# A change to a kernel

A Trainium2 kernel in Tile for eight cores. Each change is traced through the code before it is run; then its result is given, and at the end why.

## The inputs

From the reference program:

~~~python
D_MODEL = 1024
BATCH = 1
SEQ = 512
DEPTH = 2
DEC_BATCH = 1
DEC_SEQ = 512
PAST_LEN = 128
N_META = 16
GRID_W = 64
Q_BLOCK = 128
RMS_EPS = 1e-6
ROPE_THETA = 10000.0
MLA_HEADS = 4
MLA_Q_RANK = 384
MLA_KV_RANK = 256
MLA_NOPE = 128
MLA_ROPE = 64
MLA_V = 128
MLA_QK = MLA_NOPE + MLA_ROPE
CONV_DIM = D_MODEL // 2
CONV_WIDTH = 3
IN0_SPLITS = (MLA_Q_RANK, MLA_KV_RANK, MLA_ROPE, CONV_DIM, CONV_DIM, CONV_DIM)
IN0_DIM = MLA_Q_RANK + MLA_KV_RANK + MLA_ROPE + 3 * CONV_DIM
MIX0_DIM = MLA_HEADS * MLA_V + CONV_DIM
GQA_Q_HEADS = 8
GQA_KV_HEADS = 2
GQA_GROUP = GQA_Q_HEADS // GQA_KV_HEADS
GQA_HEAD_DIM = 128
AXIAL_DIM = GQA_HEAD_DIM // 2
IN1_DIM = (GQA_Q_HEADS + 2 * GQA_KV_HEADS) * GQA_HEAD_DIM
MIX1_DIM = GQA_Q_HEADS * GQA_HEAD_DIM
FFN_HIDDEN = ((8 * D_MODEL + 3 * 256 - 1) // (3 * 256)) * 256
N_EVEN = (DEPTH + 1) // 2
N_ODD = DEPTH // 2
kernel_name = 'hybrid_mla_conv_gqa_axial_encoder'
_drawn_inputs = setup_float32
def setup_float32(seed: int = 0) -> dict:
    key = jax.random.key(0)
    ks = jax.random.split(key, 22)
    def dense(k, shape, fan_in):
        return jax.random.normal(k, shape, jnp.float32) * fan_in ** -0.5
    def gain(k, shape):
        return 1.0 + 0.02 * jax.random.normal(k, shape, jnp.float32)
    return {
        'x_prompt': jax.random.normal(ks[0], (BATCH, SEQ, D_MODEL), jnp.float32),
        'x_sample': jax.random.normal(ks[1], (DEC_BATCH, DEC_SEQ, D_MODEL), jnp.float32),
        'meta_tokens': jax.random.normal(ks[2], (N_META, D_MODEL), jnp.float32),
        'mix_norm_g': gain(ks[3], (DEPTH, D_MODEL)),
        'ffn_norm_g': gain(ks[4], (DEPTH, D_MODEL)),
        'mla_w_in': dense(ks[5], (N_EVEN, D_MODEL, IN0_DIM), D_MODEL),
        'mla_q_a_g': gain(ks[6], (N_EVEN, MLA_Q_RANK)),
        'mla_kv_a_g': gain(ks[7], (N_EVEN, MLA_KV_RANK)),
        'mla_w_uq': dense(ks[8], (N_EVEN, MLA_Q_RANK, MLA_HEADS * MLA_QK), MLA_Q_RANK),
        'mla_w_ukv': dense(ks[9], (N_EVEN, MLA_KV_RANK, MLA_HEADS * (MLA_NOPE + MLA_V)), MLA_KV_RANK),
        'mla_q_g': gain(ks[10], (N_EVEN, MLA_QK)),
        'mla_k_g': gain(ks[11], (N_EVEN, MLA_QK)),
        'conv_w': dense(ks[12], (N_EVEN, CONV_WIDTH, CONV_DIM), CONV_WIDTH),
        'even_w_out': dense(ks[13], (N_EVEN, MIX0_DIM, D_MODEL), MIX0_DIM),
        'gqa_w_qkv': dense(ks[14], (N_ODD, D_MODEL, IN1_DIM), D_MODEL),
        'gqa_q_g': gain(ks[15], (N_ODD, GQA_HEAD_DIM)),
        'gqa_k_g': gain(ks[16], (N_ODD, GQA_HEAD_DIM)),
        'odd_w_out': dense(ks[17], (N_ODD, MIX1_DIM, D_MODEL), MIX1_DIM),
        'ffn_w1': dense(ks[18], (DEPTH, D_MODEL, FFN_HIDDEN), D_MODEL),
        'ffn_w3': dense(ks[19], (DEPTH, D_MODEL, FFN_HIDDEN), D_MODEL),
        'ffn_w2': dense(ks[20], (DEPTH, FFN_HIDDEN, D_MODEL), FFN_HIDDEN),
    }
def setup_float32(seed=0):
    import zlib
    import numpy as np
    out = dict(_drawn_inputs(seed))
    spreads = {}
    factors = {'ffn_norm_g': 3.177,
     'mla_q_a_g': 8.0,
     'mla_kv_a_g': 8.0,
     'mla_q_g': 8.0,
     'mla_k_g': 8.0,
     'gqa_q_g': 24.251,
     'gqa_k_g': 23.796}
    for name, (base, spread) in spreads.items():
        noise = np.random.default_rng([zlib.crc32(name.encode()), seed]).standard_normal(out[name].shape)
        drawn = base * np.exp(spread * noise) if base else spread * noise
        out[name] = jnp.asarray(drawn.astype(out[name].dtype))
    for name, factor in factors.items():
        out[name] = (out[name] * factor).astype(out[name].dtype)
    return out
def setup_inputs():
    return {k: jnp.asarray(v).astype(jnp.bfloat16) for k, v in setup_float32(0).items()}
~~~

## The kernel

This version passes the check below. Parts that the changes do not touch are left out, as marked.

~~~python
import numpy as np
import ml_dtypes
from concourse import mybir, bass
from concourse.libnrt import PhysicalAddress, get_dma_mask_from_physical, logical_to_physical_core_id
BF = mybir.dt.bfloat16
F16 = mybir.dt.float16
F32 = mybir.dt.float32
ACT = mybir.ActivationFunctionType
ALU = mybir.AluOpType
AX = mybir.AxisListType
POOL = mybir.EngineType.Pool
EPS = 1e-6
SQ = 0.25
NW = 9
GROUP = [list(range(8))]
ALL = ("core_a", "core_b", "hbm")
def input_shard_spec():
    return {
        "x_prompt": (None, ALL, None),
        "x_sample": (None, ALL, None),
        "meta_tokens": (ALL, None),
        "ffn_w1": (None, None, "hbm"),
        "ffn_w3": (None, None, "hbm"),
        "ffn_w2": (None, "hbm", None),
    }
def _tables():
    def freqs(dim):
        return (np.float32(10000.0) ** (-np.arange(0, dim, 2, dtype=np.float32) / np.float32(dim))).astype(np.float32)
# ... lines 29 to 44 left out
def _consts():
    ident = np.eye(128, dtype=np.float32)
    perm = np.zeros((128, 128), np.float32)
    for i in range(128):
        perm[(i // 64) * 64 + (i % 64 + 32) % 64, i] = 1.0
    return np.concatenate([ident, perm], axis=1)
def pair_send(tc, cc, out_ap, in_ap, sem):
    n = 0
    for arm in tc.SwitchCoreId([POOL], n=128):
        ph = logical_to_physical_core_id(arm.logical ^ 1, 0, trn_type="TRN2")
        pa = PhysicalAddress.from_phys(ph)
        mask = get_dma_mask_from_physical(arm.pa.phys, ph)
        n = bin(mask).count("1")
        cc.remote_dma(out_ap, in_ap, remote_sem=sem, pid=pa.pnc, routing_id=pa.rid, dma_engine_mask=mask)
    return n
def root_send(tc, cc, out, in_ap, sem):
    n = 0
    for arm in tc.SwitchCoreId([POOL], n=128):
        r = arm.logical % 8
        ph = logical_to_physical_core_id(arm.logical - r, 0, trn_type="TRN2")
        pa = PhysicalAddress.from_phys(ph)
        mask = get_dma_mask_from_physical(arm.pa.phys, ph)
        if arm.logical < 8:
            n += bin(mask).count("1")
        cc.remote_dma(out[:, r, :], in_ap, remote_sem=sem, pid=pa.pnc, routing_id=pa.rid, dma_engine_mask=mask)
    return n
def kernel(tc, ins, outs):
    nc = tc.nc
    with (
        tc.sbuf_pool(name="one", bufs=1) as one,
        tc.sbuf_pool(name="wp", bufs=1) as wp,
        tc.sbuf_pool(name="tmp", bufs=2) as tmp,
        tc.psum_pool(name="ps", bufs=1) as ps,
    ):
        Kernel(tc, nc, ins, outs, one, wp, tmp, ps).run()
class Kernel:
    def __init__(self, tc, nc, ins, outs, one, wp, tmp, ps):
        self.tc, self.nc, self.ins, self.outs = tc, nc, ins, outs
        self.one, self.wp, self.tmp, self.ps = one, wp, tmp, ps
        self.wdma = []
        self.depth, self.hold = 3, None
        self.flip = 0
    def T(self, name, shape, dt, tag=None, bufs=1):
        return self.one.tile(shape, dt, name=name, tag=tag or name, bufs=bufs)
    def B(self, shape, dt, name):
        return self.tmp.tile(shape, dt, name=name, tag="big", bufs=8)
    def S2(self, dt=F32):
        return self.ps.tile([128, 2, 512 if dt == F32 else 1024], dt, name="pS", tag="S", bufs=2)
    def M(self, dt=F32):
        return self.ps.tile([128, 512 if dt == F32 else 1024], dt, name="pM", tag="M", bufs=4)
    def paced(self, ins):
        self.wdma.append(ins)
        if self.hold is not None:
            self.tc.add_manual_dep(
# ... lines 99 to 104 left out
        if len(self.wdma) > self.depth:
            self.tc.add_manual_dep(
# ... lines 107 to 109 left out
    def wload(self, name, src, k, width, tag="wc", parts=4):
        bufs = NW if tag == "wc" else 1
        t = self.wp.tile([128, k, width], BF, name=name, tag=tag, bufs=bufs)
        step = (k + parts - 1) // parts
        for a in range(0, k, step):
            b = min(k, a + step)
            self.paced(self.nc.sync.dma_start(out=t[:, a:b, :], in_=src[:, a:b, :]))
        return t
    def wcols(self, name, w2d, c0, c1, **kw):
        v = w2d.rearrange("(k p) n -> p k n", p=128)
        return self.wload(name, v[:, :, c0:c1], w2d.shape[0] // 128, c1 - c0, **kw)
    def load_ffn13(self, l, parts=(0, 1, 2)):
        w1, w3 = self.ins["ffn_w1"][l], self.ins["ffn_w3"][l]
        if parts[0] == 0:
            self.w1, self.w3 = [], []
        for i in parts:
            a, b = ((0, 512), (512, 1024), (1024, 1408))[i]
            self.w1.append(self.wcols(f"w1_{l}_{i}", w1, a, b))
            self.w3.append(self.wcols(f"w3_{l}_{i}", w3, a, b))
    def load_ffn2(self, l):
        v = self.ins["ffn_w2"][l].rearrange("(k p) n -> p k n", p=128)
        self.w2 = [self.wload(f"w2_{l}_{i}", v[:, a:b, :], b - a, 1024) for i, (a, b) in enumerate([(0, 4), (4, 8), (8, 11)])]
    def rstd(self, out, ss, n, eps=EPS, mul=1.0):
        self.nc.scalar.activation(out, ss, ACT.Ln, bias=eps / mul ** 2, scale=1.0 / n / mul ** 2)
        self.nc.scalar.activation(out, out, ACT.Exp, scale=-0.5)
    def mm(self, out, lhsT, rhs, start, stop):
        return self.nc.tensor.matmul(out, lhsT, rhs, start=bool(start), stop=bool(stop))
    def warm(self, n):
        p = self.M()
        for _ in range(n):
            self.mm(p[:], self.ones[:], self.fill[:], True, True)
    def run(self):
        nc, tc, ins = self.nc, self.tc, self.ins
        T, B, S2, M, mm = self.T, self.B, self.S2, self.M, self.mm
        V, A, G = nc.vector, nc.scalar, nc.gpsimd
        x01 = T("x01", [66, 2, 1024], BF, "hres", 2)
        xs = [x01[:, s, :] for s in range(2)]
        ident_b = T("identb", [128, 128], BF)
        c16 = T("c16", [128, 256], F16)
        cb = nc.inline_tensor(np.eye(128, dtype=np.float32).astype(ml_dtypes.bfloat16), name="cident")
        cf = nc.inline_tensor(_consts().astype(np.float16), name="cperm")
        ct = nc.inline_tensor(_tables(), name="ctab")
        rows0, rowsA, rowsB = T("rows0", [16, 128], BF), T("rowsA", [9, 128], BF), T("rowsB", [30, 128], BF)
        nc.sync.dma_start(out=xs[0][0:64, :], in_=ins["x_prompt"][0])
        nc.scalar.dma_start(out=ident_b[:], in_=cb[:, :])
# ... lines 155 to 164 left out
        wconv = [self.wcols(f"wconv{i}", win, 704 + 512 * i, 1216 + 512 * i) for i in (1, 2, 0)]
        self.depth = 3
        wout0 = [self.wcols(f"wo0_{i}", ins["even_w_out"][0], 512 * i, 512 * i + 512) for i in range(2)]
        self.load_ffn13(0)
        self.load_ffn2(0)
        nc.gpsimd.dma_start(out=rowsA[0:3, :], in_=ins["mla_q_a_g"].rearrange("o (k p) -> (o k) p", p=128))
        nc.gpsimd.dma_start(out=rowsA[3:5, :], in_=ins["mla_kv_a_g"].rearrange("o (k p) -> (o k) p", p=128))
        for i, nm in enumerate(["mla_q_g", "mla_k_g"]):
            nc.gpsimd.dma_start(out=rowsA[5 + 2 * i:6 + 2 * i, :], in_=ins[nm][:, 0:128])
            nc.gpsimd.dma_start(out=rowsA[6 + 2 * i:7 + 2 * i, :].rearrange("o (j c) -> o j c", j=2),
                                in_=ins[nm][:, 128:192].unsqueeze(1).to_broadcast([1, 2, 64]))
        nc.gpsimd.dma_start(out=c16[:], in_=cf[:, :])
        pid_g = nc.gpsimd.partition_id()
        tab = T("tab", [128, 4, 66], F32)
        nc.gpsimd.dma_start(out=tab[:].rearrange("p a b -> p (a b)"), in_=ct[bass.ds(pid_g, 1), :, :].rearrange("o p f -> (o p) f"))
        nc.gpsimd.dma_start(out=rowsB[0:16, :], in_=ins["ffn_norm_g"].rearrange("l (k p) -> (l k) p", p=128))
        nc.gpsimd.dma_start(out=rowsB[16:28, :], in_=ins["conv_w"].rearrange("o j (k p) -> (o j k) p", p=128))
        nc.gpsimd.dma_start(out=rowsB[28:29, :], in_=ins["gqa_q_g"][:, :])
        nc.gpsimd.dma_start(out=rowsB[29:30, :], in_=ins["gqa_k_g"][:, :])
        ones = self.ones = T("ones", [128, 128], BF)
        self.fill = T("fill", [128, 512], BF)
        V.memset(ones[:], 1.0)
        V.memset(self.fill[:], 0.0)
        omask = T("omask", [128, 2, 128], BF)
        V.memset(omask[:], 0.0)
        for i in range(2):
            V.memset(omask[64 * i:64 * i + 64, i, :], 1.0)
        eone = T("eone", [128, 128], BF)
        V.memset(eone[:], 1.5)
        self.ident = c16[:, 0:128]
        perm = c16[:, 128:256]
        self.pbuf = [T(f"pbuf{i}", [128, 640], F16) for i in range(3)]
        self.vk = T("vk", [128, 5, 128], F16)
        for t in self.pbuf:
            G.memset(t[:, 528:640], 0.0)
        G.memset(self.vk[:, 4, :], 0.0)
        sndA = T("sndA", [128, 3, 8, 66], F16, "snd1")
        sndB = T("sndB", [64, 2, 8, 66], F16, "snd2")
        rcvA = T("rcvA", [128, 3, 8, 66], F16)
        rcvB = T("rcvB", [128, 2, 8, 66], F16)
        G.memset(rcvB[64:128], 0.0)
        esnd = T("esnd", [128, 32], F32)
        ercv = T("ercv", [128, 8, 32], F32)
        orcv0 = T("orcv0", [128, 8, 66], F16)
        kvrcv = T("kvrcv", [128, 2, 8, 66], F16)
        qrcv = [T(f"qrcv{i}", [128, 8, 64], F16) for i in range(2)]
        orcv1 = [T(f"orcv1_{i}", [128, 8, 64], F16) for i in range(2)]
        hrcv = [T("hrcv0", [128, 8, 132], F16), T("hrcv1", [128, 8, 128], F16)]
        rrcv = [T("rrcv0", [128, 132], F32), T("rrcv1", [128, 128], F32)]
        prcv0 = [T(f"prcv0_{i}", [128, 4, 132], F16) for i in range(2)]
        cuts = [(0, 512), (512, 768), (768, 1024)]
        prcv1 = [T(f"prcv1_{i}", [128, b - a], F16) for i, (a, b) in enumerate(cuts)]
        frcv = [T(f"frcv{i}", [128, 8, b - a], BF) for i, (a, b) in enumerate(cuts)]
        shared = [rcvA, rcvB, ercv, orcv0, kvrcv, *qrcv, *orcv1, *hrcv, *rrcv, *prcv0, *prcv1, *frcv]
        def bc(ap, n):
            return ap.unsqueeze(1).to_broadcast([ap.shape[0], n, ap.shape[-1]])
        def cols(ap, n):
            return ap.rearrange("p (a c) -> p a c", c=n)
        hT = T("hT", [128, 8, 132], F32, "hres", 2)
        hTs = hT[:].rearrange("p k (s c) -> p k s c", s=2)
        with tc.collective(replica_groups=GROUP, shared_outs=[t[:] for t in shared], sems=24) as cc:
            sem = iter(cc.sems)
            def a2a(dst, src, pat):
                s = next(sem)
                i = cc.remote_dma_broadcast_einops(dst, src, remote_sem=s, rearrange=pat)
                return lambda: cc.wait_inc(s, i, acquire=[dst])
            wp = M()
            xp = [M(BF)[:].rearrange("p (k c) -> p k c", k=8) for s in range(2)]
            gp0 = M(BF)
            with tc.manual_schedule(engines={mybir.EngineType.PE}):
                for i, n in enumerate((6, 0, 5)):
                    for _ in range(n):
                        mm(wp[:], ones[:], self.fill[:], True, True)
                    if i < 2:
                        for k in range(8):
                            nc.tensor.transpose(xp[i][:, k, 0:66], xs[i][:, 128 * k:128 * k + 128], ident_b[0:66, 0:66])
                    if i == 0:
                        nc.tensor.transpose(gp0[:, 0:16], rows0[:], ident_b[0:16, 0:16])
            gt0 = T("gt0", [128, 16], F32)
            V.tensor_copy(gt0[:], gp0[:, 0:16])
            hi0 = T("hi0", [128, 8, 132], F16, "hn", 3)
            lo0 = T("lo0", [128, 8, 132], F16, "hn", 3)
            sq0 = B([128, 8, 132], BF, "sq0")
            hi0s, lo0s, sq0s = (t[:].rearrange("p k (s c) -> p k s c", s=2) for t in (hi0, lo0, sq0))
            g0b = gt0[:, 0:8].unsqueeze(2).to_broadcast([128, 8, 66])
            with tc.manual_schedule(engines={mybir.EngineType.DVE, mybir.EngineType.Activation}):
                for s in range(2):
                    for h in (slice(0, 4), slice(4, 8)):
                        V.tensor_tensor(hi0s[:, h, s, :], xp[s][:, h, 0:66], g0b[:, h, :], op=ALU.mult)
                    A.copy(hTs[:, :, s, :], xp[s][:, :, 0:66])
                for h in range(2):
                    A.activation(sq0[:, 4 * h:4 * h + 4, :], hT[:, 4 * h:4 * h + 4, :], ACT.Square)
                f0 = [B([128, 4, 132], F32, f"f0{h}") for h in range(2)]
                for h in range(2):
                    k = slice(4 * h, 4 * h + 4)
                    for c in ((slice(0, 66), slice(66, 132)) if h == 0 else (slice(0, 132),)):
                        V.tensor_tensor(f0[h][:, :, c], hT[:, k, c], gt0[:, k].unsqueeze(2).to_broadcast([128, 4, c.stop - c.start]), op=ALU.mult)
                        V.tensor_tensor(lo0[:, k, c], f0[h][:, :, c], hi0[:, k, c], op=ALU.subtract)
            def latent(dst, w, i, m, hx, j, last=2):
                for k in range(8):
                    mm(dst, w[:, k, 128 * i:128 * i + m], hx[:, k, :], i == 0 and j == 0 and k == 0, i == last and j == 1 and k == 7)
            lk, lq = M(), M()
            gA, gB = T("gA", [128, 9], F32), T("gB", [128, 30], F32)
            r0 = T("r0", [128, 132], F32)
            r02 = B([128, 132], F32, "r02")
            cqs = B([128, 3, 132], F32, "cqs")
            sqc = B([128, 3, 132], BF, "sqc")
            cks = B([128, 2, 132], F32, "cks")
            sqk = B([128, 2, 132], BF, "sqk")
            krt = B([64, 132], F32, "krt")
            wq_h = wuq[:].rearrange("p k (h e) -> p k h e", h=4)
            wkv_h = wukv[:].rearrange("p k (h e) -> p k h e", h=4)
            wqr = T("wqr", [128, 3, 4, 64], BF)
            G.tensor_copy(wqr[:], wq_h[:, :, :, 128:192])
            wqr2 = wqr[:].rearrange("p k h e -> p k (h e)")
            cu = T("cu", [128, 4, 2, 70], F16)
            gb = T("gb", [128, 4, 132], F32)
            gcs = T("gcs", [128, 4, 132], F32, "al1")
            krs = T("krs", [128, 132], F16)
            krg = T("krg", [128, 132], F16)
            for t in (krs, krg):
                G.memset(t[64:128, :], 0.0)
            krow = T("krow", [128, 128], F16)
            G.memset(krow[:], 1.0)
            G.memset(krow[64:65, :], 2.0 ** -10)
            G.memset(cu[:], 0.0)
            pair = lambda t: t[:].rearrange("p (b t) c -> p b (t c)", b=2)
            flat = lambda t, i: t[:, i].rearrange("p r c -> p (r c)")
            nb = lambda ap: ap.rearrange("p (a c) -> p a c", a=2)
            def split(src, nt, g0, name):
                gb = gA[:, g0:g0 + nt].unsqueeze(2).to_broadcast([128, nt, 132])
                hi, lo = T(f"lhi{name}", [128, nt, 132], F16), T(f"llo{name}", [128, nt, 132], F16)
                fg = B([128, nt, 132], F32, "fg")
                V.tensor_tensor(hi[:], src, gb, op=ALU.mult)
                V.tensor_tensor(fg[:], src, gb, op=ALU.mult)
                V.tensor_tensor(lo[:], fg[:], hi[:], op=ALU.subtract)
                return hi, lo
            def up(dst, w, parts, nk):
                n = 0
                for part in parts:
                    for k in range(nk):
                        mm(dst, w(k), part[:, k, :], n == 0, n == len(parts) * nk - 1)
                        n += 1
            def conv(part, z, t):
                for k in range(8):
                    mm(z[:, 132 * (t % 2):132 * (t % 2) + 132], wconv[part][:, k, 128 * t:128 * t + 128], hi0[:, k, :], k == 0, k == 7)
            E = mybir.EngineType
            with tc.manual_schedule(engines={E.PE, E.DVE, E.Activation}):
                for k in range(8):
                    for i in range(3):
                        mm(lq[:, 132 * i:132 * i + 132], wlq[:, k, 128 * i:128 * i + 128], hi0[:, k, :], i == 0 and k == 0, False)
                ssx = M()
                for k in range(8):
                    if k == 4:
                        for kk in range(8):
                            mm(ssx[:, 0:132], ones[:], sq0[:, kk, :], kk == 0, kk == 7)
                        self.rstd(r0[:], ssx[:, 0:132], 1024)
                    for i in range(3):
                        mm(lq[:, 132 * i:132 * i + 132], wlq[:, k, 128 * i:128 * i + 128], lo0[:, k, :], False, i == 2 and k == 7)
                gpA = M(BF)
                nc.tensor.transpose(gpA[:, 0:9], rowsA[:], ident_b[0:9, 0:9])
                A.copy(gA[:], gpA[:, 0:9])
                V.tensor_tensor(cqs[:], cols(lq[:, 0:396], 132), bc(r0[:], 3), op=ALU.mult)
                A.activation(sqc[:], cqs[:], ACT.Square)
                qh = T("lhiq", [128, 3, 132], F16)
                V.tensor_tensor(qh[:], cqs[:], gA[:, 0:3].unsqueeze(2).to_broadcast([128, 3, 132]), op=ALU.mult)
                for j, hx in enumerate((hi0, lo0)):
                    for i in (0, 2, 1):
                        m = 128 if i < 2 else 64
                        latent(lk[0:m, 132 * i:132 * i + 132], wlk, i, m, hx, j, 1)
                V.tensor_tensor(cks[:], cols(lk[:, 0:264], 132), bc(r0[:], 2), op=ALU.mult)
                A.activation(sqk[:], cks[:], ACT.Square)
                V.tensor_tensor(krt[:], lk[0:64, 264:396], r0[0:64, :], op=ALU.mult)
                khl = split(cks[:], 2, 3, "k")
                for t in range(3):
                    mm(ssx[:, 132:264], ones[:], sqc[:, t, :], t == 0, t == 2)
                eq = T("eq", [128, 132], BF)
                qrs, qrg = T("qrs", [128, 264], F16), T("qrg", [128, 264], F16)
                rk, sv, wk = (B([128, 132], F32, nm) for nm in ("rk", "sv", "wk"))
                rotk = T("rotk", [64, 132], F32)
                rot = T("rotq", [128, 264], F32, "al3")
                t2, t2k = B([128, 264], F32, "t2"), B([64, 132], F32, "t2k")
                sqn, sqkn = B([128, 2, 264], F16, "sqn"), B([128, 2, 264], F16, "sqkn")
                rq, rkn = B([128, 2, 264], F32, "rq"), B([128, 2, 264], F32, "rkn")
                gpB = M(BF)
                qn, kn = [M()], [M()]
                qn.append(M())
                kn.append(M())
                qp = S2()
                def nope(raw, w, parts, nk, pr):
                    for h in (2 * pr, 2 * pr + 1):
                        up(raw[pr][:, 132 * (h % 2):132 * (h % 2) + 132], lambda k: w[:, k, h, 0:128], parts, nk)
                for pr in range(2):
                    up(qp[:, 0, 132 * pr:132 * pr + 132], lambda k: wqr2[:, k, 128 * pr:128 * pr + 128], (qh,), 3)
                nope(qn, wq_h, (qh,), 3, 0)
                for t in range(2):
                    mm(ssx[:, 264:396], ones[:], sqk[:, t, :], t == 0, t == 1)
                nope(qn, wq_h, (qh,), 3, 1)
                nc.tensor.transpose(gpB[:, 0:30], rowsB[:], ident_b[0:30, 0:30])
                A.activation(qrg[:], qp[:, 0, 0:264], ACT.Copy, scale=gA[:, 6:7])
                A.activation(rk[:], ssx[:, 264:396], ACT.Ln, bias=EPS, scale=1.0 / 256)
                A.activation(wk[:], ssx[:, 264:396], ACT.Copy, bias=EPS * SQ * SQ, scale=SQ * SQ / 256)
                A.activation(eq[:], ssx[:, 132:264], ACT.Copy, scale=EPS / 384 * SQ * SQ, bias=0.0)
                A.activation(krs[64:65, :], ssx[64:65, 264:396], ACT.Copy, scale=192 * EPS / 256 * SQ * SQ * 2.0 ** 10, bias=0.0)
                A.activation(qrs[:], qp[:, 0, 0:264], ACT.Square, scale=SQ)
                A.activation(sqn[:, 0], qn[0][:, 0:264], ACT.Square, scale=SQ)
                A.copy(gB[:], gpB[:, 0:30])
                A.activation(sqn[:, 1], qn[1][:, 0:264], ACT.Square, scale=SQ)
                A.activation(sv[:], rk[:], ACT.Exp, scale=0.5)
                A.activation(rk[:], rk[:], ACT.Exp, scale=-0.5)
                G.tensor_scalar(krg[0:64, :], krt[:], gA[0:64, 8:9], None, op0=ALU.mult)
                kr2 = B([64, 132], F32, "kr2")
                G.tensor_tensor(kr2[:], krt[:], krt[:], op=ALU.mult)
                G.tensor_tensor(krs[0:64, :], kr2[:], wk[0:64, :], op=ALU.mult)
                mm(qp[:, 1, 264:396], perm, krg[:], True, False)
                mm(qp[:, 1, 0:264], perm, qrg[:], False, True)
                V.tensor_tensor(cols(t2k[:], 66), cols(qp[0:64, 1, 264:396], 66), bc(tab[0:64, 1, :], 2), op=ALU.mult)
                V.tensor_tensor(cols(t2[:], 66), cols(qp[:, 1, 0:264], 66), bc(tab[:, 1, :], 4), op=ALU.mult)
                G.tensor_tensor(cols(rotk[:], 66), cols(krg[0:64, :], 66), bc(tab[0:64, 0, :], 2), op=ALU.mult)
                G.tensor_tensor(cols(rot[:], 66), cols(qrg[:], 66), bc(tab[:, 0, :], 4), op=ALU.mult)
                G.tensor_tensor(rotk[:], rotk[:], t2k[:], op=ALU.add)
                G.tensor_tensor(rotk[:], rotk[:], sv[0:64, :], op=ALU.mult)
                V.tensor_tensor(rot[:], rot[:], t2[:], op=ALU.add)
                G.tensor_tensor(r02[:], r0[:], r0[:], op=ALU.mult)
                nope(kn, wkv_h, khl, 2, 0)
                nope(kn, wkv_h, khl, 2, 1)
                for pr in range(2):
                    A.activation(sqkn[:, pr], kn[pr][:, 0:264], ACT.Square, scale=SQ)
                ssq = S2()
                for pr in range(2):
                    for hh in range(2):
                        c = slice(132 * hh, 132 * hh + 132)
                        mm(ssq[:, pr, c], ones[:], sqn[:, pr, c], True, False)
                        mm(ssq[:, pr, c], omask[:, hh, :], qrs[:, 132 * pr:132 * pr + 132], False, False)
                        mm(ssq[:, pr, c], eone[:], eq[:], False, True)
                A.activation(rq[:], ssq[:, :, 0:264], ACT.Ln, bias=EPS * EPS * 192, scale=1.0 / (SQ * SQ))
                ssk = S2()
                for pr in range(2):
                    for hh in range(2):
                        c = slice(132 * hh, 132 * hh + 132)
                        mm(ssk[:, pr, c], ones[:], sqkn[:, pr, c], True, False)
                        mm(ssk[:, pr, c], krow[:], krs[:], False, True)
                A.activation(rkn[:], ssk[:, :, 0:264], ACT.Ln, bias=EPS * EPS, scale=1.0 / (192 * SQ * SQ))
                A.activation(rq[:], rq[:], ACT.Exp, scale=-0.5)
                A.activation(rkn[:], rkn[:], ACT.Exp, scale=-0.5)
                vn = S2()
                for h in range(4):
                    up(vn[:, h // 2, 132 * (h % 2):132 * (h % 2) + 132], lambda k: wkv_h[:, k, h, 128:256], khl[:1], 2)
                for pr in range(2):
                    c = slice(264 * pr, 264 * pr + 264)
                    V.scalar_tensor_tensor(flat(sndA, 0)[:, c], qn[pr][:, 0:264], gA[:, 5:6], rq[:, pr, :], op0=ALU.mult, op1=ALU.mult)
                sBq = sndB[:, 0].rearrange("p (pr hh s) c -> p pr hh (s c)", pr=2, hh=2)
                for hh in range(2):
                    q = slice(64 * hh, 64 * hh + 64)
                    (G, V)[hh].tensor_tensor(sBq[:, :, hh, :], nb(rot[q, :]), rq[q, :, 132 * hh:132 * hh + 132], op=ALU.mult)
                for pr in range(2):
                    c = slice(264 * pr, 264 * pr + 264)
                    V.scalar_tensor_tensor(flat(sndA, 1)[:, c], kn[pr][:, 0:264], gA[:, 7:8], rkn[:, pr, :], op0=ALU.mult, op1=ALU.mult)
                    G.tensor_tensor(cols(flat(sndB, 1)[:, c], 132), bc(rotk[:], 2), cols(rkn[0:64, pr, :], 132), op=ALU.mult)
                V.tensor_tensor(flat(sndA, 2).rearrange("p (b h c) -> p b h c", b=2, h=2), vn[:, :, 0:264].rearrange("p b (h c) -> p b h c", h=2),
                                rk[:].unsqueeze(1).unsqueeze(1).to_broadcast([128, 2, 2, 132]), op=ALU.mult)
                gw = T("gw", [128, 12], F32)
                V.tensor_copy(gw[:], gB[:, 16:28])
                wB = a2a(rcvB[0:64], sndB[:], "R p f S c -> S p f R c")
                wA = a2a(rcvA[:, 0:2], sndA[:, 0:2], "R p f S c -> S p f R c")
                wV = a2a(rcvA[:, 2], sndA[:, 2], "R p S c -> S p R c")
                z0 = S2()
                for t in range(4):
                    conv(0, z0[:, t // 2], t)
                V.tensor_tensor(gcs[:].rearrange("p (b t) c -> p b t c", b=2), z0[:, :, 0:264].rearrange("p b (t c) -> p b t c", t=2),
                                r02[:].unsqueeze(1).unsqueeze(1).to_broadcast([128, 2, 2, 132]), op=ALU.mult)
                z1 = [M(), M()]
                for b in range(2):
                    for t in (2 * b, 2 * b + 1):
                        conv(1, z1[b], t)
                    c4 = cu[:, 2 * b:2 * b + 2]
                    z4 = z1[b][:, 0:264].rearrange("p (t s c) -> p t s c", t=2, s=2)
                    g4 = gcs[:, 2 * b:2 * b + 2, :].rearrange("p t (s c) -> p t s c", s=2)
                    V.tensor_tensor(c4[:, :, :, 1:65], z4[:, :, :, 0:64], g4[:, :, :, 0:64], op=ALU.mult)
                    V.tensor_tensor(c4[:, :, :, 67:69], z4[:, :, :, 64:66], g4[:, :, :, 64:66], op=ALU.mult)
            dg01 = T("dg01", [128, 2, 4, 128], BF, "al0")
            dg = [dg01[:, 0], dg01[:, 1], T("dg2", [128, 4, 128], BF)]
            for j in range(3):
                G.tensor_tensor(dg[j][:], bc(self.ident, 4), gw[:, 4 * j:4 * j + 4].unsqueeze(2).to_broadcast([128, 4, 128]), op=ALU.mult)
            z2 = []
            def conv2(half):
                z2.append(M())
                for t in (2 * half, 2 * half + 1):
                    conv(2, z2[half], t)
            def gate(b):
                V.tensor_tensor(gb[:, 2 * b:2 * b + 2, :], cols(z2[b][:, 0:264], 132), bc(r0[:], 2), op=ALU.mult)
            conv2(0)
            gate(0)
            ev = esnd[:].rearrange("p (t s e) -> p t s e", t=4, s=2)
            for e, pos in enumerate((1, 64, 67, 68)):
                G.tensor_copy(ev[:, :, :, e], cu[:, :, :, pos])
            s3 = next(sem)
            i3 = cc.remote_dma_broadcast_einops(ercv[:], esnd[:], remote_sem=s3, repeat="R p f -> S p R f")
            wA()
            wB()
            wV()
            yc = T("yc", [128, 4, 132], F16)
            def conv_tail():
                cc.wait_inc(s3, i3, acquire=[ercv[:]])
                evp = T("evp", [128, 10, 4, 2, 4], F32, "al2")
                G.memset(evp[:], 0.0)
                G.tensor_copy(evp[:, 1:9].rearrange("p r t s e -> p r (t s e)"), ercv[:])
                G.tensor_copy(evp[:, 0, :, :, 1], evp[:, 8, :, :, 3])
                G.tensor_copy(evp[:, 9, :, :, 2], evp[:, 1, :, :, 0])
                for (off, src), pos in zip(((0, 1), (2, 0), (0, 3), (2, 2)), (0, 65, 66, 69)):
                    G.tensor_copy(cu[:, :, :, pos], evp[:, bass.ds(pid_g + off, 1), :, :, src].rearrange("p o t s -> p (o t) s"))
            conv_tail()
            yp = []
            def conv_pe(b):
                if b == 0:
                    yp.append(S2())
                for i in range(2):
                    t = 2 * b + i
                    for j in range(3):
                        mm(yp[0][:, b, 136 * i:136 * i + 136], dg[j][:, t, :], cu[:, t, :, j:j + 68], j == 0, j == 2)
            def conv_out(b):
                y4 = yc[:].rearrange("p t (s c) -> p t s c", s=2)
                g4 = gb[:].rearrange("p t (s c) -> p t s c", s=2)
                y = yp[0][:, b, 0:272].rearrange("p (t s c) -> p t s c", t=2, s=2)
                t = slice(2 * b, 2 * b + 2)
                V.tensor_tensor(y4[:, t, :, 0:64], y[:, :, :, 0:64], g4[:, t, :, 0:64], op=ALU.mult)
                V.tensor_tensor(y4[:, t, :, 64:66], y[:, :, :, 66:68], g4[:, t, :, 64:66], op=ALU.mult)
            osnd0 = T("osnd0", [128, 528], F16, "osnd")
            fl = lambda t, i: t[:, i].rearrange("p r c -> p (r c)")
            wo = []
            def out0(last):
                if last:
                    wo.append(a2a(orcv0[:], osnd0[:].rearrange("p (s c) -> p s c", s=8), "R p S c -> S p R c"))
            self.attention("a0", [([fl(rcvA, 0)], fl(rcvA, 1)), ([fl(rcvB, 0)], fl(rcvB, 1))], fl(rcvA, 2), 528, osnd0, 5, lambda g: out0(True),
                           {"fill": lambda: conv2(1), 0: lambda: gate(1), "c3": lambda: conv_pe(0), "c4": lambda: conv_pe(1),
                            4: lambda: conv_out(0), "end": lambda: conv_out(1)})
            h1 = T("h1", [128, 8, 132], F32, "hres", 2)
            hg = T("hg0", [128, 8, 132], F16, "hn", 3)
            sqh = B([128, 8, 132], BF, "sqh")
            pj = [M(), M(), M()]
            where = lambda o: pj[o // 3][:, 132 * (o % 3):132 * (o % 3) + 132]
            with tc.manual_schedule(engines={mybir.EngineType.DVE}):
                for k in range(4, 8):
                    for o in range(8):
                        mm(where(o), wout0[o // 4][:, k, 128 * (o % 4):128 * (o % 4) + 128], yc[:, k - 4, :], k == 4 and o % 3 == 0, False)
                wo[0]()
                for o0, o1 in ((0, 3), (3, 6), (6, 8)):
                    for o in range(o0, o1):
                        for h in range(4):
                            mm(where(o), wout0[o // 4][:, h, 128 * (o % 4):128 * (o % 4) + 128], fl2(orcv0, h), False, h == 3 and o == o1 - 1)
                    pv = cols(pj[o0 // 3][:, 0:132 * (o1 - o0)], 132)
                    self.land(h1, hT[:, o0:o1, :], pv, hg, sqh, gB[:, 0:8], o0, o1, 132)
            w2 = self.w2
            g = self.ffn_hidden(cc, sem, hg, self.fold(sqh, ((0, 3), (3, 6), (6, 8)), 132), hrcv[0], rrcv[0], 132)
            psnd = [T(f"psnd0_{i}", [128, 4, 132], F16, f"al{i + 2}") for i in range(2)]
            waits = []
            for half in range(2):
                for b in range(2):
                    p = M()
                    self.ffn_tiles(p, b, half, g["P"], w2)
                    A.copy(psnd[half][:, 2 * b:2 * b + 2, :], cols(p[:, 0:264], 132))
                s5 = next(sem)
                i5 = pair_send(tc, cc, prcv0[half][:], psnd[half][:], s5)
                waits.append((s5, i5, prcv0[half]))
            wqkv = [self.wcols(f"wqkv{i}", ins["gqa_w_qkv"][0], 512 * i, 512 * i + 512) for i in (2, 0, 1)]
            wout1 = [self.wcols(f"wo1_{i}", ins["odd_w_out"][0], 512 * i, 512 * i + 512) for i in range(2)]
            self.w1, self.w3 = [self.wcols("w1_1_0", ins["ffn_w1"][1], 0, 512)], []
            h1b = T("h1b", [128, 8, 132], F32, "hres", 2)
            hq = T("hg1", [128, 8, 132], F16, "hn", 3)
            sqb = B([128, 8, 132], BF, "sqb")
            for half in range(2):
                s5, i5, pr = waits[half]
                cc.wait_inc(s5, i5, acquire=[pr[:]])
                sl = slice(4 * half, 4 * half + 4)
                G.tensor_tensor(h1[:, sl, :], h1[:, sl, :], pr[:], op=ALU.add)
            for half in range(2):
                for b in range(2):
                    p = M()
                    self.ffn_tiles(p, b, half, g["O"], w2)
                    o0 = 4 * half + 2 * b
                    self.land(h1b, h1[:, o0:o0 + 2, :], cols(p[:, 0:264], 132), hq, sqb, gt0[:, 8:16], o0, o0 + 2, 132)
            sqb2 = self.fold(sqb, ((0, 2), (2, 4), (4, 6), (6, 8)), 132)
            kvsnd = T("kvsnd", [128, 2, 8, 66], F16, "snd1")
            qsnd2 = T("qsnd", [128, 2, 8, 64], F16, "snd2")
            qsnd = [qsnd2[:, a] for a in range(2)]
            hqs = hq[:].rearrange("p k (s c) -> p k s c", s=2)
            r1 = B([128, 132], F32, "r1")
            e1 = T("e1", [128, 132], BF)
            e1q = e1[:].rearrange("p (s c) -> p s c", s=2)
            q4 = [t.rearrange("p (v j s) c -> p v j (s c)", v=2, j=2) for t in qsnd]
            kv6 = kvsnd[:].rearrange("p f (v j s) c -> p f j v (s c)", v=2, j=2)
            def head_a(raw, n, cw, grow, later=False):
                sq = B([128, 512], F16, "hs1")
                A.activation(sq[:, 0:n], raw, ACT.Square, scale=SQ)
                gq = B([128, 512], F16, "hg1")
                A.activation(gq[:, 0:n], raw, ACT.Copy, scale=gB[:, grow:grow + 1])
                xs, xc = B([128, 512], F16, "hx1"), B([128, 512], F16, "hc1")
                def products():
                    V.tensor_tensor(cols(xs[:, 0:n], cw), cols(gq[:, 0:n], cw), bc(tab[:, 3, 0:cw], n // cw), op=ALU.mult)
                    G.tensor_tensor(cols(xc[:, 0:n], cw), cols(gq[:, 0:n], cw), bc(tab[:, 2, 0:cw], n // cw), op=ALU.mult)
                if not later:
                    products()
                return sq, xs, xc, products
            def head_b(h, pp):
                (sq, xs, xc, _), n, cw, mul, out, shape = h
                mm(pp[:, 0:n], ones[:], sq[:, 0:n], True, False)
                ne = n // (2 * cw)
                for i in range(ne):
                    mm(pp[:, 2 * cw * i:2 * cw * (i + 1)], ones[:], e1q[:, :, 0:cw], False, i == ne - 1)
                r = B([128, 512], F32, "hr1")
                self.rstd(r[:, 0:n], pp[:, 0:n], 128 * SQ * SQ, EPS * EPS, mul)
                return r
            def head_c(h, r):
                (sq, xs, xc, _), n, cw, mul, out, shape = h
                pm1 = M()
                mm(pm1[:, 0:n], perm, xs[:, 0:n], True, False)
                mm(pm1[:, 0:n], self.ident, xc[:, 0:n], False, True)
                shp = lambda ap: ap.rearrange(shape[0], **shape[1])
                return lambda: V.tensor_tensor(out, shp(pm1[:, 0:n]), shp(r[:, 0:n]), op=ALU.mult)
            E = mybir.EngineType
            with tc.manual_schedule(engines={E.PE, E.DVE, E.Activation}):
# ... lines 586 to 591 left out
                def raw_mm(u, raw, js):
                    a, v = u // 2, u % 2
                    for j in js:
                        for k in range(8):
                            c = 256 * j + 128 * a
                            mm(raw[:, 128 * j:128 * j + 128], wqkv[1 + v][:, k, c:c + 128], hqs[:, k, :, 0:64], k == 0, k == 7)
                def unit(u, raw):
                    return (head_a(raw[:, 0:256], 256, 64, 28, u == 3), 256, 64, 128 ** -0.5, q4[u // 2][:, u % 2], ("p (j x) -> p j x", dict(j=2)))
                uk = (head_a(kv[0][:, 0:264], 264, 66, 29), 264, 66, 1.0, kv6[:, 0, 0], ("p (v x) -> p v x", dict(v=2)))
                ssx = M()
                for k, t in enumerate(sqb2):
                    mm(ssx[:, 0:132], ones[:], t, k == 0, k == len(sqb2) - 1)
                A.activation(e1[:], ssx[:, 0:132], ACT.Copy, scale=EPS / 1024 * SQ * SQ, bias=0.0)
                self.rstd(r1[:], ssx[:, 0:132], 1024)
                raw = M()
                raw_mm(0, raw, (0,))
# ... lines 608 to 637 left out
            def third():
                self.hold, self.held = head_c(u3, r3[0])(), self.depth
                wq.append(a2a(qrcv[1][:], qsnd[1], "R p S c -> S p R c"))
                wq[1]()
                self.w3.append(self.wcols("w3_1_0", self.ins["ffn_w3"][1], 0, 512))
                self.load_ffn13(1, (1, 2))
                self.load_ffn2(1)
                self.warm(2)
            osnd1 = T("osnd1", [128, 2, 512], F16, "osnd")
            wo = []
            def out1(gi):
                wo.append(a2a(orcv1[gi][:], osnd1[:, gi].rearrange("p (s c) -> p s c", s=8), "R p S c -> S p R c"))
# ... lines 650 to 653 left out
            hf = T("hf", [128, 8, 128], F16, "hn", 3)
            sqf = B([128, 8, 128], BF, "sqf")
            h1v = h1b[:].rearrange("p k (s c) -> p k s c", s=2)
            pj = [M(), M(), M(), M()]
# ... lines 658 to 671 left out
            def down(which, i):
# ... lines 673 to 682 left out
                else:
# ... lines 684 to 686 left out
                    cc.wait_inc(*waits1[i], acquire=[prcv1[i][:]])
                    fs = T(f"fsnd{i}", [128, b - a], BF)
                    V.tensor_tensor(fs[:], p[:, 0:b - a], prcv1[i][:], op=ALU.add)
                    s10 = next(sem)
# ... lines 691 to 703 left out
    def land(self, h, res, pv, hg, sq, gain, o0, o1, N):
        nc = self.nc
        hv = h[:, o0:o1, :]
        if len(pv.shape) == 4:
            nc.vector.tensor_tensor(hv.rearrange("p o (s c) -> p o s c", s=2), res, pv, op=ALU.add)
        else:
            nc.vector.tensor_tensor(hv, res, pv, op=ALU.add)
        nc.vector.tensor_tensor(hg[:, o0:o1, :], hv, gain[:, o0:o1].unsqueeze(2).to_broadcast([128, o1 - o0, N]), op=ALU.mult)
        nc.scalar.activation(sq[:, o0:o1, :], hv, ACT.Square)
    def fold(self, sq, pieces, N):
        G = self.nc.gpsimd
        w = pieces[0][1] - pieces[0][0]
        acc, out = self.B([128, w, N], F32, "acc"), self.B([128, w, N], BF, "accb")
        G.tensor_tensor(acc[:], sq[:, 0:w, :], sq[:, w:2 * w, :], op=ALU.add)
        for a, b in pieces[2:-1]:
            G.tensor_tensor(acc[:], acc[:], sq[:, a:b, :], op=ALU.add)
        a, b = pieces[-1]
        if b - a < w:
            G.tensor_copy(out[:, b - a:w, :], acc[:, b - a:w, :])
        G.tensor_tensor(out[:, 0:b - a, :], acc[:, 0:b - a, :], sq[:, a:b, :], op=ALU.add)
        return [out[:, i, :] for i in range(w)]
    def ffn_hidden(self, cc, sem, hg, sq, hr, rr, N):
        nc, mm = self.nc, self.mm
# ... lines 727 to 733 left out
        for who, gi in [(t[0], int(t[1])) for t in plan.split()]:
# ... lines 735 to 741 left out
                for x, w in enumerate((self.w1, self.w3)):
# ... lines 743 to 745 left out
                    if first and x == 1:
                        ss = self.S2()
                        for k, t in enumerate(sq):
                            mm(ss[:, 0, 0:N], self.ones[:], t, k == 0, k == len(sq) - 1)
                        self.rstd(r["O"][:], ss[:, 0, 0:N], 1024)
                        i2 = pair_send(self.tc, cc, rr[:], r["O"][:], s2)
# ... lines 752 to 759 left out
        self.tc.add_manual_dep(pl.ins, si.ins.name, mybir.DependencyInfo(mybir.DependencyClass.NoSync, mybir.DependencyReason.DATA),
                               reason="table")
        return gs
    def ffn_tiles(self, p, b, half, g, w2):
        for i in range(2):
            c = 512 * half + 256 * b + 128 * i
            for j in range(11):
                self.mm(p[:, 132 * i:132 * i + 132], w2[j // 4][:, j % 4, c:c + 128], g[:, j, :], j == 0, j == 10)
    def attention(self, name, qk, vT, nq, osnd, per, done, hooks):
        nc, mm = self.nc, self.mm
        V, A = nc.vector, nc.scalar
# ... lines 771 to 774 left out
        def scores(t):
            n = width(t)
            S = self.S2()
            for j in range(2):
                for i, (q, k) in enumerate(qk):
                    mm(S[0:n, j, 0:264], q[t // 4 if len(q) > 1 else 0][:, 128 * (t % 4 if len(q) > 1 else t):][:, 0:n], k[:, 264 * j:264 * j + 264], i == 0, i == len(qk) - 1)
            st[t] = S
        def maxes(t):
            n = width(t)
            S = st[t]
            m = self.tmp.tile([128, 4], F32, name="st", tag="st", bufs=6)
            V.tensor_reduce(m[0:n, 1:2], S[0:n, :, 0:264], axis=AX.XY, op=ALU.max, negate=True)
            st[t] = (S, m)
        def exps(t):
            n = width(t)
            S, m = st[t]
            Pt = self.pbuf[t % 3]
            A.activation(Pt[0:n, 0:528].rearrange("p (a b) -> p a b", a=2), S[0:n, :, 0:264], ACT.Exp, bias=m[0:n, 1:2],
                         accum_out=m[0:n, 2:3])
            st[t] = (m, Pt)
        def recip(t):
            n = width(t)
            m, Pt = st[t]
            r = self.tmp.tile([128, 1], F16, name="sr", tag="sr", bufs=4)
            with nc.allow_low_precision(reason="one rounding of a softmax row's factor to fp16"):
                V.reciprocal(r[0:n], m[0:n, 2:3])
            rs[t] = r
        def transp(t):
            n = width(t)
            m, Pt = st[t]
            tp = self.M(F16)
            for kt in range(5):
                nc.tensor.transpose(tp[:, 128 * kt:128 * kt + n], Pt[0:n, 128 * kt:128 * kt + 128], self.ident[0:n, 0:n])
            st[t] = tp
        def copy(t):
            n = width(t)
            tp = st[t][:].rearrange("p (k q) -> p k q", k=8)
            pT = self.B([128, 5, 128], F16, "pT")
            if t % 2:
                V.tensor_copy(pT[:, :, 0:n], tp[:, 0:5, 0:n])
            else:
                A.copy(pT[:, :, 0:n], tp[:, 0:5, 0:n])
            st[t] = pT
# ... lines 818 to 835 left out
            def evict():
                if end:
                    V.tensor_tensor(osnd[:, 256 * b:256 * b + o0 + n], o[:, 0:o0 + n], r[:, 0:o0 + n], op=ALU.mult)
                if t % per == per - 1 or t == nt - 1:
                    done(t // per)
            return evict
        rs = {}
        E = mybir.EngineType
# ... lines 844 to 887 left out
def fl2(t, h):
    return t[:, 2 * h:2 * h + 2, :].rearrange("p r c -> p (r c)")
~~~

## The check

Each version is built for the chip and then run in the instruction-level simulator with its race detector on. The run must end, and the outputs must be finite and agree with the reference within bounds. A version can fail by a data race, a semaphore race, a deadlock, NaN or inf, wrong values, a read of memory that it has not written, or a refusal by the build. The simulator fills memory that was never written with NaN and refuses most reads of bytes that still belong to an earlier tile. Tile gives a tile its slot at its first write; tiles of one tag take their slots in the order in which the code first writes them, while other ready work may be reordered; a deadlock over slots is found when the kernel is built.

## Change 1, to the kernel above

~~~diff
--- before.py
+++ after.py
@@ -332,13 +332,14 @@
                     for i in (0, 2, 1):
                         m = 128 if i < 2 else 64
                         latent(lk[0:m, 132 * i:132 * i + 132], wlk, i, m, hx, j, 1)
+                for t in range(3):
+                    mm(ssx[:, 132:264], ones[:], sqc[:, t, :], t == 0, t == 2)
+                eq = T("eq", [128, 132], BF)
+                A.activation(eq[:], ssx[:, 132:264], ACT.Copy, scale=EPS / 384 * SQ * SQ, bias=0.0)
                 V.tensor_tensor(cks[:], cols(lk[:, 0:264], 132), bc(r0[:], 2), op=ALU.mult)
                 A.activation(sqk[:], cks[:], ACT.Square)
                 V.tensor_tensor(krt[:], lk[0:64, 264:396], r0[0:64, :], op=ALU.mult)
                 khl = split(cks[:], 2, 3, "k")
-                for t in range(3):
-                    mm(ssx[:, 132:264], ones[:], sqc[:, t, :], t == 0, t == 2)
-                eq = T("eq", [128, 132], BF)
                 qrs, qrg = T("qrs", [128, 264], F16), T("qrg", [128, 264], F16)
                 rk, sv, wk = (B([128, 132], F32, nm) for nm in ("rk", "sv", "wk"))
                 rotk = T("rotk", [64, 132], F32)
@@ -362,16 +363,13 @@
                 nope(qn, wq_h, (qh,), 3, 1)
                 nc.tensor.transpose(gpB[:, 0:30], rowsB[:], ident_b[0:30, 0:30])
                 A.activation(qrg[:], qp[:, 0, 0:264], ACT.Copy, scale=gA[:, 6:7])
+                A.activation(qrs[:], qp[:, 0, 0:264], ACT.Square, scale=SQ)
                 A.activation(rk[:], ssx[:, 264:396], ACT.Ln, bias=EPS, scale=1.0 / 256)
                 A.activation(wk[:], ssx[:, 264:396], ACT.Copy, bias=EPS * SQ * SQ, scale=SQ * SQ / 256)
-                A.activation(eq[:], ssx[:, 132:264], ACT.Copy, scale=EPS / 384 * SQ * SQ, bias=0.0)
                 A.activation(krs[64:65, :], ssx[64:65, 264:396], ACT.Copy, scale=192 * EPS / 256 * SQ * SQ * 2.0 ** 10, bias=0.0)
-                A.activation(qrs[:], qp[:, 0, 0:264], ACT.Square, scale=SQ)
                 A.activation(sqn[:, 0], qn[0][:, 0:264], ACT.Square, scale=SQ)
                 A.copy(gB[:], gpB[:, 0:30])
                 A.activation(sqn[:, 1], qn[1][:, 0:264], ACT.Square, scale=SQ)
-                A.activation(sv[:], rk[:], ACT.Exp, scale=0.5)
-                A.activation(rk[:], rk[:], ACT.Exp, scale=-0.5)
                 G.tensor_scalar(krg[0:64, :], krt[:], gA[0:64, 8:9], None, op0=ALU.mult)
                 kr2 = B([64, 132], F32, "kr2")
                 G.tensor_tensor(kr2[:], krt[:], krt[:], op=ALU.mult)
@@ -386,17 +384,20 @@
                 G.tensor_tensor(rotk[:], rotk[:], sv[0:64, :], op=ALU.mult)
                 V.tensor_tensor(rot[:], rot[:], t2[:], op=ALU.add)
                 G.tensor_tensor(r02[:], r0[:], r0[:], op=ALU.mult)
-                nope(kn, wkv_h, khl, 2, 0)
-                nope(kn, wkv_h, khl, 2, 1)
-                for pr in range(2):
-                    A.activation(sqkn[:, pr], kn[pr][:, 0:264], ACT.Square, scale=SQ)
                 ssq = S2()
-                for pr in range(2):
+                def ssqs(pr):
                     for hh in range(2):
                         c = slice(132 * hh, 132 * hh + 132)
                         mm(ssq[:, pr, c], ones[:], sqn[:, pr, c], True, False)
                         mm(ssq[:, pr, c], omask[:, hh, :], qrs[:, 132 * pr:132 * pr + 132], False, False)
                         mm(ssq[:, pr, c], eone[:], eq[:], False, True)
+                nope(kn, wkv_h, khl, 2, 0)
+                A.activation(sqkn[:, 0], kn[0][:, 0:264], ACT.Square, scale=SQ)
+                A.activation(sv[:], rk[:], ACT.Exp, scale=0.5)
+                ssqs(0)
+                nope(kn, wkv_h, khl, 2, 1)
+                A.activation(sqkn[:, 1], kn[1][:, 0:264], ACT.Square, scale=SQ)
+                ssqs(1)
                 A.activation(rq[:], ssq[:, :, 0:264], ACT.Ln, bias=EPS * EPS * 192, scale=1.0 / (SQ * SQ))
                 ssk = S2()
                 for pr in range(2):
@@ -405,6 +406,7 @@
                         mm(ssk[:, pr, c], ones[:], sqkn[:, pr, c], True, False)
                         mm(ssk[:, pr, c], krow[:], krs[:], False, True)
                 A.activation(rkn[:], ssk[:, :, 0:264], ACT.Ln, bias=EPS * EPS, scale=1.0 / (192 * SQ * SQ))
+                A.activation(rk[:], rk[:], ACT.Exp, scale=-0.5)
                 A.activation(rq[:], rq[:], ACT.Exp, scale=-0.5)
                 A.activation(rkn[:], rkn[:], ACT.Exp, scale=-0.5)
                 vn = S2()
~~~

### Trace

1. Hunks in order.
 - Hunk 1: the three `ssx[:, 132:264]` matmuls and the `eq` write move up, before `cks`; `eq` is now read from the `ssx` bank (tag "M") earlier.
 - Hunk 2: the ACT write of `qrs` moves up one place. The old `eq` line goes. Both Exp lines, `sv` from `rk` and `rk` in place, leave this place (tag "big").
 - Hunk 3: `ssq` (tag "S") is filled by `ssqs(pr)`, interleaved with `nope(kn, ...)`; the `sv` Exp is placed after `sqkn[:, 0]`.
 - Hunk 4: `rk` Exp with scale -0.5 moves after the `rkn` Ln.

2. Hunk 1. Is `sqc` written before the moved matmuls? `A.activation(sqc[:], cqs[:], ACT.Square)` precedes the latent loop, so yes for t = 0, 1, 2. The `ssx` bank's columns 0:132 belong to a closed group, read by `self.rstd(r0[:], ssx[:, 0:132], 1024)` earlier. The start at t = 0 clears bits over the whole bank, as the Trainium skill's PSUM page says, but no group there is open. `latent` writes `lk`, a different tile. `eq[:]` then reads 132:264 on ACT; the later start into 264:396 clears bits, not data, and Tile orders the two engines on that bank. Does eq keep its reader? `mm(ssq[:, pr, c], eone[:], eq[:], False, True)` still comes later. This closes.

3. Hunk 2, `qrs`. It reads `qp[:, 0, 0:264]`, written by the `up` calls before. Bank 1 of `qp` receives the `perm` products later, in a different bank. `qrs` still precedes its reader, the `omask` matmul. Closed by the `up(qp[:, 0, ...])` line.

4. Hunk 2, `rk` and `sv`. `rk` is written by `A.activation(rk[:], ssx[:, 264:396], ACT.Ln, ...)`. The new ACT order is `rk` Ln, `wk`, `krs` row 64, `sqn` 0, `gB`, `sqn` 1, `sqkn` 0, `sv` Exp 0.5, `sqkn` 1, `rq` Ln, `rkn` Ln, `rk` Exp -0.5. Does the in-place Exp destroy the log before `sv` takes it? No: the `sv` Exp comes first. The reader of the final `rk`, the `V.tensor_tensor(flat(sndA, 2)...)` line, is traced after it. The `rk` side closes.

5. Who reads `sv`, and where? The unchanged line is `G.tensor_tensor(rotk[:], rotk[:], sv[0:64, :], op=ALU.mult)`, in hunk 3's leading context, before `V.tensor_tensor(rot[:], rot[:], t2[:], ...)`, `r02` and `ssq = S2()`. The only write, `A.activation(sv[:], rk[:], ACT.Exp, scale=0.5)`, now comes after `nope(kn, wkv_h, khl, 2, 0)`. So the code reads `sv` before it has been written at all.

6. Could something else have filled `sv`? It comes from `B([128, 132], F32, nm)` for "rk", "sv", "wk"; the call gives no contents, and no other printed line writes it. Could GpSimd be scheduled later, past the ACT write? GpSimd is outside the manual schedule, but Tile builds dependencies from the traced order: at the read there is no earlier writer to wait on, and the later write becomes a write-after-read that waits for the read. Delay therefore cannot save it; the read precedes the write on every schedule. The tile also has no slot yet, since a "big" slot is given at the first write. The read thus meets bytes never written under that name, or another tile's bytes among the 8 slots. Its product would pass through `rotk` into `sndB[:, 1]`.

7. Remaining places. `ssqs(0)` reads `sqn[:, 0]`, `qrs` columns 0:132 and 0:132 (hh = 0, 1; `c` selects 0:132 then 132:264) and `eq`, all written earlier. `ssqs(1)` reads `sqn[:, 1]` and `qrs` 132:264. `pr` selects bank 0 or 1 of the `S2` tile, and each (pr, hh) group closes before the next starts; the intervening `kn[1]` matmuls go to their own tile. `rq` reads `ssq` only after `ssqs(1)`. `ssq` takes the second of the two "S" slots while `qp` may hold the other. `sqkn` halves are each written before `ssk` reads them. No further fault.

8. Weighing. The certain fault is the GpSimd read of `sv` ahead of its only write, fixed by the traced order. A refusal while building, a scheduling cycle between that read and the slot, or NaN downstream are other ways it might surface; the root event is the unwritten read. The forecast is a failure by a read of memory that was never written.

Verdict before the run: it reads memory that it has not written, or goes out of bounds (chance of passing: 3 in 100).

### Result

The version read memory that it had not written, or went out of bounds.

~~~text
concourse.bass_interp.WorkerFailure: Worker process crashed during simulation: 1 (exit code 1), 2 (exit code 1), 3 (exit code 1), 4 (exit code 1), 5 (exit code 1), 6 (exit code 1), 7 (exit code 1), 8 (exit code 1)
Worker 1 raised RuntimeError: Attempt to read data for sbuf tensor sv_477 (id: 94) accessed memory that's potentially conflicting with
- wk_478 (line 90, id: 95)
(The other workers' errors are in this exception's `raised`, and on stderr.)
~~~

## Trying a fix

Steps 5 and 6 found this fault. The refused read is of `sv_477` (id 94), and the message names `wk_478` (line 90, id 95) as the tile with possibly conflicting bytes: another "big" tile from the same `B` call list. The GpSimd multiply must follow the moved Exp.

~~~diff
--- before.py
+++ after.py
@@ -382,5 +382,4 @@
                 G.tensor_tensor(cols(rot[:], 66), cols(qrg[:], 66), bc(tab[:, 0, :], 4), op=ALU.mult)
                 G.tensor_tensor(rotk[:], rotk[:], t2k[:], op=ALU.add)
-                G.tensor_tensor(rotk[:], rotk[:], sv[0:64, :], op=ALU.mult)
                 V.tensor_tensor(rot[:], rot[:], t2[:], op=ALU.add)
                 G.tensor_tensor(r02[:], r0[:], r0[:], op=ALU.mult)
@@ -395,4 +394,5 @@
                 A.activation(sqkn[:, 0], kn[0][:, 0:264], ACT.Square, scale=SQ)
                 A.activation(sv[:], rk[:], ACT.Exp, scale=0.5)
+                G.tensor_tensor(rotk[:], rotk[:], sv[0:64, :], op=ALU.mult)
                 ssqs(0)
                 nope(kn, wkv_h, khl, 2, 1)
~~~

The multiply is now traced after the Exp that fills `sv`, and still before `rotk` is read for `sndB[:, 1]`. At the write of `rkn` the "big" tiles still needed are `rk`, `r02`, `sqkn`, `rq` and `rkn`, below the 8 slots even if `sv` or `sqn` lags. The four "M" tiles `qn` and `kn` fit once `ssx` and `gpB` are read. A slot cycle among left-out lines remains a small risk, so a pass is likely. Chance of passing: 93 in 100.

The patched version passed the check.

The run confirms that moving the multiply behind the Exp closes the fault, and no second one showed; the patched version was not run on a chip. The patch cures it and keeps the later `sv` and `rk` Exps; it gives up only the multiply's early place. The forecast counts `sqkn` among the "big" tiles still needed at the write of `rkn`; its last readers, the `ssk` matmuls, come before that write, so four of the named tiles are needed there, not five. `sv` has no other printed reader.

## Why change 1 failed

Tile builds dependencies from the traced order, and a tile gets its slot at its first write, by the rule stated with the check. A read traced ahead of the only write therefore has neither a writer to wait for nor a slot of its own. Before the change the `sv` Exp stood ahead of the multiply, and that protected it.

A chip would be harmed too (not run): by the code, `rotk` would be scaled by bytes that are not `sv`, and the product goes through `sndB` to the keys.

The trace in hindsight. The forecast was right. Step 5 decided it, and step 6 showed that no GpSimd delay helps. Step 6 left two sources open, "bytes never written under that name, or another tile's bytes among the 8 slots"; the message points to the second. The other ways of surfacing in step 8, a refusal, a scheduling cycle or NaN, did not come first. Step 1 is false in one detail: the `qrs` write does not move up one place, it moves up past the `rk`, `wk`, `eq` and `krs` writes; this did not bear on the result. The patched version's pass fits steps 2 to 4 and 7, which found no fault in the other moves, though no run tested those moves one by one.

To carry over. When a change moves the only write of a tile later within traced code, find every read of that tile, on other engines and in unchanged context lines too, and check that each still follows the write.
